# Gated delta-rule layer, then attention layer, each with residual LayerNorm

A Trainium2 kernel in Tile, and a series of changes to it. Each change is traced through the code, then its result is given.

The kernel handles 256 tokens of width 1024. A spine of TensorE projections (`z_first`, `kq_head`, `v_head`, `z_tile`, later `out_half`, `bv`, `b_head`, `bz`) runs in program order, and generator chains for convolution, Gram matrices, block inverses, solves, normalisation and attention are slotted in between its steps. `Pipeline` steps a chain when its modelled `Clock` says the operands are there and the engine is not too far ahead, and lower ranks go first; this fixes the order in which the instructions are written down. Weights stream in as units of 1024 columns, and `high()` on ScalarE and `low()` on VectorE split each into two float32r parts, so a projection other than `z_first` is three matmuls per chunk. Tile derives the semaphores from that written order and gives slots by tag: `x_sb`, `zs` and `V` share tag "x", the `inv` tiles share tags with the LayerNorm rows, and PSUM is two pools of four banks tracked by `free` and `end`.

## The inputs

The reference program's inputs, by name, type and shape:

~~~text
x: float32 [1, 256, 1024]
a_w_in: float32 [1, 1024, 4112]
a_conv_w: float32 [1, 4, 3072]
a_A_log: float32 [1, 8]
a_dt_bias: float32 [1, 8]
a_norm_w: float32 [1, 128]
a_w_out: float32 [1, 1024, 1024]
a_ln_g: float32 [1, 1024]
a_ln_b: float32 [1, 1024]
b_w_kv: float32 [1024, 2048]
b_w_in: float32 [1, 1024, 2048]
b_w_out: float32 [1, 1024, 1024]
b_ln_g: float32 [1, 1024]
b_ln_b: float32 [1, 1024]
~~~

## The kernel

This version passes the check below. Parts that the changes do not touch are left out, as marked.

~~~python
import numpy as np
from contextlib import ExitStack
import concourse.bacc as bacc
import concourse.bass as bass
import concourse.tile as tile
from concourse import mybir
from concourse._compat import with_exitstack
from concourse.bass_utils import run_bass_kernel_spmd
from concourse.masks import make_identity
F32 = mybir.dt.float32
F32R = mybir.dt.float32r
U8 = mybir.dt.uint8
AF = mybir.ActivationFunctionType
ALU = mybir.AluOpType
PSUM = bass.MemoryType.PSUM
DRAM = bass.MemoryType.DRAM
P = 128
T = 256
NT = T // P
D = 1024
KC = D // P
H = 8
ALPHA = 4 ** 0.25
QSCALE = P ** -0.5
RMS_EPS = 1e-6
LN_EPS = 1e-5
NEG = -1e30
NU = 9
NR = 5
NA, NB = 4, 4
RANKS = [0.5, 1.5, 4.5, 6, 8, 8]
AHEAD = 900
STEP = 1
MAXLOW = 3
R_E = 5
R_KQ, R_V, R_Z, R_INV, R_SOLVE, R_ATT, R_BZ = 5, 5, 2, 2, 2, 5, 1
INVERSE = [('gpsimd', 'p'), ('gpsimd', 'p')]
START = 650.0
WARM = 9
SPINE = ([("z", 0)] + [("kq", h) for h in range(8)] + [("v", h) for h in range(4)] + [("z", 1)]
         + [("v", h) for h in range(4, 8)] + [("z", 2), ("z", 3)])
def granules():
    g = []
    for what, i in SPINE:
        if what == "kq":
            g.append((("k", i), "a_w_in", 0, 8, 1024 + i * P, P))
            g.append((("q", i), "a_w_in", 0, 8, i * P, P))
        elif what == "v":
            g.append((("v", i), "a_w_in", 0, 8, 2048 + i * P, P))
        else:
            g.append((("z", i), "a_w_in", 0, 8, 3072 + i * 256, 256))
    def halves(name, w, c0):
        for k in range(2):
            for c in range(2):
                g.append(((name, c, k), w, 4 * k, 4, c0 + c * 512, 512))
    halves("o", "a_w_out", 0)
    for c in range(2):
        for k in range(2):
            g.append((("bv", c, k), "b_w_kv", 4 * k, 4, 1024 + c * 512, 512))
    for h in range(H):
        g.append((("bk", h), "b_w_kv", 0, 8, h * P, P))
        g.append((("bq", h), "b_w_in", 0, 8, h * P, P))
    for h in range(H):
        g.append((("bz", h), "b_w_in", 0, 8, 1024 + h * P, P))
    halves("bo", "b_w_out", 0)
    return g
# ... lines 67 to 86 left out
class Clock:
    def __init__(self, nc):
        self.t = {}
        self.wrote, self.last, self.old = {}, {}, {}
        self.dge, self.dma = 0.0, 3200.0
        self.table = None
        for name in ("tensor", "scalar", "vector", "gpsimd", "sync"):
            setattr(self, name, _Noted(getattr(nc, name), self))
    @staticmethod
    def span(ap):
        step = ap.ap[0][0]
        lo = ap.offset % step if step else ap.offset
        return lo, lo + 1 + sum((n - 1) * abs(s) for s, n in list(ap.ap)[1:])
    @staticmethod
    def size(ap):
        n = 1
        for _, m in list(ap.ap)[1:]:
            n *= m
        return n
    def ready(self, ap, eng=None):
        if not hasattr(ap, "offset"):
            ap = ap[tuple(slice(None) for _ in ap.shape)]
        lo, hi = self.span(ap)
        return max([t + self.latency(e, eng) for a, b, t, e in self.wrote.get(ap.tensor.name, ())
                    if a < hi and lo < b], default=None)
    @staticmethod
    def latency(src, dst):
        if src is None:
            return 0
        if dst == mybir.EngineType.PE:
            return 0 if src == dst else 250
        return 200 if src == mybir.EngineType.PE else 130
    def rotate(self, ring, tile, bufs):
        ring.append(tile.name)
        if len(ring) > bufs + 1:
            self.old[tile.name] = ring[-1 - bufs]
    def note(self, ins):
# ... lines 124 to 145 left out
        else:
            if ins.opcode == "Matmult":
                passes = 4 if reads[0].dtype == F32 and not ins.is_transpose else 1
                m = self.size(reads[1])
                rate = 2.4 if reads[0].dtype == F32 else 2.26
                cost = max(passes * self.size(reads[0]) / rate, min(passes, 2) * m / 1.2 + 2) + 1
                if reads[0].ap[0][1] <= 32:
                    cost = 15
                cost *= 2 if start < 5800 else 1
            elif eng == mybir.EngineType.Activation:
                cost = 80 + 0.833 * n + 1.05 * scalars + 65 * (len(outs) > 1)
                func = {AF.Silu: 1, AF.Exp: 2}.get(getattr(ins, "func", None))
                if func and func != self.table:
                    self.table = func
                    cost += 1280
            elif eng == mybir.EngineType.DVE:
                psum = any(a.tensor.name.startswith("ps_") for a in reads)
                single = ins.opcode in ("TensorCopy", "TensorScalarPtr") and len(reads) - bool(scalars) == 1
                cost = 68 + scalars + n * (6 if ins.opcode == "Reciprocal" else 0.52 if single and not psum else 1.042)
            elif ins.opcode == "TensorTensor":
                cost = 155 + 1.75 * n if ins.outs[0].bass_ap.tensor.name.startswith("inv") else 800 + 190 * n
            else:
                cost = 100 + n
            end = start + cost
            self.t[eng] = end
        for o in outs:
            lo, hi = self.span(o)
            w = self.wrote.setdefault(o.tensor.name, [])
            w[:] = [e for e in w if not (lo <= e[0] and e[1] <= hi)] + [(lo, hi, end, src)]
        for a in outs + reads:
            self.last[a.tensor.name] = max(self.last.get(a.tensor.name, 0.0), end)
class _Noted:
    def __init__(self, eng, clock):
        self._eng, self._clock = eng, clock
    def __getattr__(self, name):
        f = getattr(self._eng, name)
        def call(*args, **kw):
            r = f(*args, **kw)
            self._clock.note(r.ins)
            return r
        return call
class Pipeline:
    ENGINES = {"t": mybir.EngineType.PE, "a": mybir.EngineType.Activation,
               "v": mybir.EngineType.DVE, "p": mybir.EngineType.Pool}
    def __init__(self, clock):
        self.clock, self.chains, self.n, self.ahead = clock, [], 0, AHEAD
        self.others = lambda: []
    def at(self, e):
        return self.clock.t.get(self.ENGINES[e], START)
    def now(self):
        return self.at("t")
    def there(self, ap, e):
        t = self.clock.ready(ap, self.ENGINES[e])
        return t is not None and t <= max(self.now(), self.at(e))
    def idle(self, engines):
        return all(self.at(e) <= self.now() + self.ahead for e in engines if e in "av")
    def can(self, c):
        engines, needs = c[2]
        return self.idle(engines) and all(n() if callable(n) else self.there(n, engines[0]) for n in needs)
    def add(self, gen, rank=5):
        self.n += 1
        self.chains.append([rank, self.n, ("t", ()), gen])
        self.chains.sort(key=lambda c: c[:2])
    def step(self, c):
        need = next(c[3], None)
        if need is None:
            self.chains.remove(c)
        else:
            c[2] = need
    def serve(self):
        def once():
            extra = self.others()
            for c in list(self.chains) + [None]:
                while extra and (c is None or extra[0][0] <= c[0]):
                    _, can, do = extra.pop(0)
                    if can:
                        do()
                        return True
                if c is not None and self.can(c):
                    self.step(c)
                    return True
            return False
        while once():
            pass
    def run(self, steps):
        for _ in steps:
            self.serve()
    def wait(self, until):
        start = self.now()
        while not until():
            self.serve()
            if until():
                break
            self.clock.t[self.ENGINES["t"]] = self.now() + 40
            if self.now() > start + 1e5:
                raise RuntimeError("the chains wait for each other")
    def operands(self, *aps):
        self.wait(lambda: all(self.there(a, "t") for a in aps))
@with_exitstack
def body(ctx, tc, x, xt, cst_in, w0, wp, a_ln_g, a_ln_b, b_ln_g, b_ln_b, out):
# ... lines 246 to 249 left out
    def rot(pool, shape, dtype, tag, name, bufs):
        assert tag in ("raw", "hi", "lo") or free(tag)(), (tag, name)
        t = pool.tile(shape, dtype, tag=tag, name=name, bufs=bufs)
        nc.rotate(rings.setdefault(tag, [bufs]), t, bufs)
        return t
    def free(tag, n=1):
        def test():
            ring = rings.get(tag, [9])
            last = len(ring) - ring[0]
            return all(ring[i] in ended for i in range(max(1, last), max(1, last + n)))
        return test
    def end(*tiles):
        ended.update(getattr(t, "tensor", t).name for t in tiles)
    cst = ctx.enter_context(tc.tile_pool(name="cst", bufs=1))
    act = ctx.enter_context(tc.tile_pool(name="act", bufs=1))
    tmp = ctx.enter_context(tc.tile_pool(name="tmp", bufs=2))
    wraw = ctx.enter_context(tc.tile_pool(name="wraw", bufs=NR))
    whl = ctx.enter_context(tc.tile_pool(name="whl", bufs=NU))
    dram = ctx.enter_context(tc.tile_pool(name="scr", bufs=1, space=DRAM))
    psA = ctx.enter_context(tc.tile_pool(name="psA", bufs=NA, space=PSUM))
    psB = ctx.enter_context(tc.tile_pool(name="psB", bufs=NB, space=PSUM))
    def f32(ap):
        return ap.bitcast(F32)
    def bank(shape, name):
        return rot(psB, [P] + shape, F32, "b", name, NB)
    def acc(name):
        ring = rings.get("a", [9])
        old = ring[-NA] if len(ring) > NA else None
        pipe.wait(lambda: free("a")() and (old is None or nc.last[old] + 150 <= pipe.now() + 50))
        return rot(psA, [P, 512], F32, "a", name, NA)
    def small(name, shape=(P, NT, H)):
        return cst.tile(list(shape), F32, name=name)
    specs, idx = [], {}
    for key, _, _, nk, _, n in granules():
        idx[key] = len(specs)
        specs.append((nk, n))
    units = [(j, s) for j, (nk, n) in enumerate(specs) for s in range(0, nk * n, 1024)]
    first = {}
    for u, (j, s) in enumerate(units):
        first.setdefault(j, u)
    raws, hls, lows_due = {}, {}, []
    n_raw, n_split, n_used = [2], [2], [0]
    def load_raw():
        u = n_raw[0]
        raws[u] = rot(wraw, [P, 1024], F32, "raw", f"raw{u}", NR)
        n_raw[0] += 1
        nc.sync.dma_start(raws[u], wp[u - 2])
    def high():
        u = n_split[0]
        n = specs[units[u][0]][1]
        n_split[0] += 1
        hi = rot(whl, [P, 1024], F32R, "hi", f"hi{u}", NU)
        lo = rot(whl, [P, 1024], F32R, "lo", f"lo{u}", NU)
        hls[u] = [w.rearrange("p (k n) -> p k n", n=n) for w in (hi, lo)]
        nc.scalar.copy(hi, raws[u])
        lows_due.append((u, hi, lo))
    def low():
        u, hi, lo = lows_due.pop(0)
        nc.vector.tensor_sub(lo, raws.pop(u), f32(hi))
        if n_raw[0] < len(units):
            load_raw()
    def rank(u):
        d = u - n_used[0]
        return RANKS[min(d, len(RANKS) - 1)]
    def splits():
        r = []
        if lows_due:
            u, hi, _ = lows_due[0]
            r.append((rank(u), pipe.idle("v") and pipe.there(hi, "v"), low))
        u = n_split[0]
        if u < min(len(units), n_used[0] + NU) and len(lows_due) < MAXLOW:
            free = u < NU + 2 or nc.last[hls[u - NU][1].tensor.name] <= max(pipe.now(), pipe.at("a"))
            r.append((rank(u) + 0.1, free and pipe.idle("a") and pipe.there(raws[u], "a"), high))
        return sorted(r, key=lambda e: e[0])
    class Granule:
        def __init__(self, key):
            self.j = idx[key]
        def __getitem__(self, k):
            n = specs[self.j][1]
            u, k = first[self.j] + k * n // 1024, k % (1024 // n)
            pipe.wait(lambda: n_split[0] - len(lows_due) > u)
            return [w[:, k, :] for w in hls[u]]
    class Chunks:
        def __init__(self, w, kcs):
            self.w, self.kcs = w, kcs
        def __getitem__(self, i):
            return self.w[self.kcs[i]]
    def release(key):
        j = idx[key]
        n_used[0] = max(n_used[0], max(u + 1 for u in range(len(units)) if units[u][0] == j))
    def proj_fm(ps, w, th, tl):
        for kc in range(KC):
            wh, wl = w[kc]
            pipe.operands(wh, wl, th[:, kc, :], tl[:, kc, :])
            nc.tensor.matmul(ps, wh, th[:, kc, :], start=(kc == 0), stop=False)
            nc.tensor.matmul(ps, wh, tl[:, kc, :], start=False, stop=False)
            nc.tensor.matmul(ps, wl, th[:, kc, :], start=False, stop=(kc == KC - 1))
            if kc % STEP == STEP - 1:
                yield
    def proj_tm(ps, w, kcs, t, th, tl, start, stop):
        sl = slice(t * P, (t + 1) * P)
        for i, kc in enumerate(kcs):
            wh, wl = w[i]
            pipe.operands(wh, wl, th[:, kc, sl], tl[:, kc, sl])
            last = i == len(kcs) - 1
            nc.tensor.matmul(ps, th[:, kc, sl], wh, start=(start and i == 0), stop=False)
            nc.tensor.matmul(ps, th[:, kc, sl], wl, start=False, stop=False)
            nc.tensor.matmul(ps, tl[:, kc, sl], wh, start=False, stop=(stop and last))
            if last or i % STEP == STEP - 1:
                yield
    x_sb = act.tile([P, KC, T], F32, tag="x", name="x_sb")
    zraw = act.tile([P, KC, 272], F32, tag="ME", name="zraw")
    xv = x[0].rearrange("(t p) d -> p t d", p=P)
    cst_sb = cst.tile([P, 113], F32, name="cst_sb")
    cw = cst_sb[:, 0:97]
    dtb = cst_sb[:, 97:105].unsqueeze(1)
    alog = cst_sb[:, 105:113].unsqueeze(1)
    pieces = [slice(0, 1), slice(1, 2), slice(2, 4), slice(4, 6), slice(6, 8)]
    for k in pieces:
        nc.sync.dma_start(x_sb[:, k], xt[:, k])
        nc.scalar.dma_start(zraw[:, k], w0[:, k])
    nc.sync.dma_start(cst_sb, cst_in)
    for _ in range(NR):
        load_raw()
    ones = cst.tile([P, P], F32, name="ones")
    nc.vector.memset(ones, 1.0)
    warm = cst.tile([P, 1], F32, name="warm")
    nc.scalar.activation(warm, ones[:, 0:1], AF.Exp)
    ps_warm = acc("ps_warm")
    def keep_warm(n):
        for _ in range(n):
            nc.tensor.matmul(ps_warm[:, 0:P], ones, ones, start=True, stop=True)
    keep_warm(WARM)
    end(ps_warm)
    ident = cst.tile([P, P], F32, name="ident")
    make_identity(tc.nc, ident)
    ups = cst.tile([P, P], F32, name="ups")
    nc.gpsimd.affine_select(ups, ones, pattern=[[1, P]], compare_op=ALU.is_ge, fill=0.0,
                            base=0, channel_multiplier=-1)
    lows = cst.tile([P, P], F32, name="lows")
    nc.gpsimd.affine_select(lows, ones, pattern=[[-1, P]], compare_op=ALU.is_gt, fill=0.0,
                            base=0, channel_multiplier=1)
    qmask = cst.tile([P, T], F32, name="qmask")
# ... lines 393 to 395 left out
    half = cst.tile([P, 16], F32, name="half")
    nc.gpsimd.memset(half, 0.5)
    nhalf = cst.tile([P, 16], F32, name="nhalf")
    nc.gpsimd.memset(nhalf, -0.5)
    mf = cst.tile([P, 4, 16], F32, name="mf")
    for op, base, sign in ((ALU.is_ge, -16, 1), (ALU.is_ge, 31, -1)):
        nc.gpsimd.affine_select(mf, ones[:, 0:64].rearrange("p (a b) -> p a b", a=4) if sign > 0 else mf,
                                pattern=[[-32 * sign, 4], [0, 16]], compare_op=op, fill=0.0,
                                base=base, channel_multiplier=sign)
    for k in range(3):
        nc.gpsimd.tensor_add(mf[:, 3, :], mf[:, 3, :], mf[:, k, :])
    m32 = cst.tile([P, 1, 32], U8, name="m32")
    nc.gpsimd.memset(m32, 0)
    nc.gpsimd.tensor_copy(m32[:, 0, 0:16], mf[:, 3, :])
    blocks = [slice(32 * b, 32 * b + 32) for b in range(4)]
    XI = [cst.tile([P, 8, 32], F32, name=f"XI{g}") for g in range(2)]
    for b in blocks:
        for g in range(2):
            nc.gpsimd.tensor_copy(XI[g][b], ident[b, b].unsqueeze(1).to_broadcast([32, 8, 32]))
    xh = act.tile([P, KC, T], F32R, tag="xh", name="xh")
    xl = act.tile([P, KC, T], F32R, tag="xl", name="xl")
    def x_part(hi, lo, raw):
        yield "a", [raw]
        nc.scalar.copy(hi, raw)
        yield "v", [hi]
        nc.vector.tensor_sub(lo, raw, f32(hi))
    for k in pieces:
        pipe.add(x_part(xh[:, k], xl[:, k], x_sb[:, k]), 0)
    pipe.others = splits
    ME = act.tile([P, H, 2, 384], F32, tag="ME", name="ME")
    M = [ME[:, h, 0, :] for h in range(H)]
    E = [ME[:, h, 1, :] for h in range(H)]
    beta = small("beta")
    bag = cst.tile([P, NT, 16], F32, name="bag")
    gcs = cst.tile([P, 3, H], F32, name="gcs")
    nnw = cst.tile([P, 1], F32, name="nnw")
    n_E, n_D, n_ba = [0], [0], [0]
    def taps():
        yield "v", [cst_sb]
        nc.vector.tensor_scalar_mul(nnw, cw[:, 96:97], -1.0)
    def gates(ps):
        bc = [P, NT, H]
        for t in range(NT):
            yield "v", [ps[t][:, 256:272]]
            nc.vector.tensor_copy(bag[:, t, :], ps[t][:, 256:272])
            n_ba[0] += 1
        y, e, ea = small("gy"), small("ge"), small("ea", (P, 1, H))
        nc.vector.tensor_add(y, bag[:, :, H:16], dtb.to_broadcast(bc))
        nc.vector.scalar_tensor_tensor(e, y, -1.0, y, op0=ALU.mult, op1=ALU.min)
        nc.scalar.activation(e, e, AF.Exp)
# ... lines 446 to 490 left out
    def conv(ps, ft, dst, then=None):
        yield "a", [ps, cst_sb, free("cv")]
        cv = rot(tmp, [P, T], F32, "cv", "cv", 6)
        nc.scalar.activation(cv, ps, AF.Copy, scale=cw[:, 72 + ft:73 + ft])
        for sh in (1, 2, 3):
            k = 3 - sh
            yield "v", [cv]
            nc.vector.scalar_tensor_tensor(cv[:, sh:], ps[:, 0:T - sh], cw[:, 24 * k + ft:24 * k + ft + 1],
                                           cv[:, sh:], op0=ALU.mult, op1=ALU.add)
        end(ps)
        yield "a", [cv, lambda: n_E[0] == H]
        if dst is None:
            nc.scalar.activation(cv, cv, AF.Silu)
        else:
            nc.scalar.activation(dst, cv, AF.Silu)
            end(cv)
        if then is not None:
            yield from then
        return cv
    kq = [act.tile([P, 4, 2, T], F32, tag=f"kq{i}", name=f"kq{i}") for i in range(2)]
    ssk = small("ssk", (P, H, NT))
    ssq = small("ssq", (P, H, NT))
    cneg = small("cneg", (P, H, NT))
    nk = small("nk", (P, H, NT))
    md = dram.tile([2, 8, P + 1, P], F32, name="md")
    td = dram.tile([2, 2, 8, 8, 16, 16], F32, name="td")
    def fl(a):
        return a.rearrange("p h t -> p (h t)")
    def kq_head(h):
        for i, nm in enumerate("kq"):
            ps = acc("ps_kq")
            yield from proj_fm(ps[:, 0:T], Granule((nm, h)), xh, xl)
            release((nm, h))
            dst = kq[h // 4][:, h % 4, i, :]
            pipe.add(conv(ps[:, 0:T], h + (8 if i == 0 else 0), dst, gs_head(h) if i else None), R_KQ)
    def gs_head(h):
        kqh = kq[h // 4][:, h % 4]
        yield "a", [kqh, free("sq")]
        sq = rot(tmp, [P, T], F32, "sq", "sq", 2)
        nc.scalar.activation(sq, kqh[:, 1, :], AF.Square)
        yield "t", [kqh, free("b", 2)]
        g0, g1 = bank([2, T], "ps_g0"), bank([2, T], "ps_g1")
        nc.tensor.matmul(g0, kqh[:, 0, 0:P], kqh, start=True, stop=True)
        nc.tensor.matmul(g1[:, :, 0:P], kqh[:, 0, P:T], kqh[:, :, P:T], start=True, stop=True)
        yield "t", [sq]
        for t in range(NT):
            nc.tensor.matmul(g1[:, 0, P + t:P + t + 1], sq[:, t * P:(t + 1) * P], ones[:, 0:1],
                             start=True, stop=True)
        end(sq)
        yield "v", [g0, g1, E[h]]
        for t, gt in enumerate((g0, g1)):
            if t:
                nc.vector.tensor_copy(ssq[:, h, :], g1[:, 0, P:P + NT])
            jk = rot(tmp, [P, P], F32, "jk", "jk", 2)
            end(jk)
            nc.vector.tensor_tensor_reduce(jk, gt[:, 0, 0:P], ident, op0=ALU.mult, op1=ALU.add,
                                           accum_out=ssk[:, h, t:t + 1], scale=1.0, scalar=0.0)
        cn = cneg[:, h, :]
        yield "v", [ssk[:, h, :]]
        nc.vector.tensor_scalar_add(ssk[:, h, :], ssk[:, h, :], RMS_EPS)
        yield "v", [ssk[:, h, :]]
        nc.vector.reciprocal(cn, ssk[:, h, :])
        yield "v", [cn]
        nc.vector.scalar_tensor_tensor(cn, cn, -1.0, beta[:, :, h], op0=ALU.mult, op1=ALU.mult)
        yield "v", [cn]
        for gt, sl, t in ((g0, slice(0, 2 * P), 0), (g1, slice(2 * P, 3 * P), 1)):
            w = sl.stop - sl.start
            nc.vector.scalar_tensor_tensor(ME[:, h, :, sl], gt[:, :, 0:w], cn[:, t:t + 1],
                                           E[h][:, sl].unsqueeze(1).to_broadcast([P, 2, w]),
                                           op0=ALU.mult, op1=ALU.mult)
        end(g0, g1)
        yield "p", [M[h]]
        dst = md[h // 4].rearrange("(t h) j i -> h j t i", t=NT)[h % 4, 0:P]
        nc.gpsimd.dma_start(dst, bass.AP(tensor=M[h].tensor, offset=M[h].offset,
                                         ap=[M[h].ap[0], [256, 2], [1, P]]))
        n_md[h // 4] += 1
        if n_md[h // 4] == 4:
            pipe.add(inverse(h // 4), R_INV)
    n_md = [0, 0]
    n_gs = [0]
    TR = {}
    n_inv = [0, 0]
    def inverse(grp):
        inv = act.tile([64, 4, 16, 16], F32, tag="ag" if grp == 0 else "ab", name=f"inv{grp}")
        mb, tr, prod = inv[:, 0], inv[:, 1:3], inv[:, 3]
        blk = md[grp, 0, 0:16, 0:16]
        nc.gpsimd.dma_start(mb, bass.AP(tensor=blk.tensor, offset=blk.offset,
                                        ap=[[16 * (P + 1), 64]] + list(blk.ap)))
        nc.gpsimd.tensor_tensor(fl(nk)[:, 8 * grp:8 * grp + 8], fl(ssk)[:, 8 * grp:8 * grp + 8],
                                half[:, 0:8], op=ALU.pow)
        n_gs[0] += 1
        T = act.tile([P, 2048], F32, tag=f"kq{grp}", name=f"TR{grp}")
        nc.gpsimd.memset(T, 0.0)
        RR = TR[grp] = T[:, 0:1024].rearrange("p (q c) -> p q c", q=8)
        TC = T[:, 1024:1536].rearrange("p (w q c) -> p w q c", w=2, q=8)
        T64 = T[0:64, 1536:2048].rearrange("p (q c) -> p q c", q=8)
        t16 = tr[:, 0]
        nc.gpsimd.memset(t16, 0.0)
        nc.gpsimd.memset(t16.rearrange("p a b -> p (a b)")[:, 0::17], 1.0)
        eng, e = INVERSE[grp]
        eng = getattr(nc, eng)
        yield e, [inv]
        for j in range(15):
            m, r = 15 - j, j + 1
            eng.tensor_mul(prod[:, 0:m, 0:r], mb[:, j, r:16].unsqueeze(2).to_broadcast([64, m, r]),
                           t16[:, j, 0:r].unsqueeze(1).to_broadcast([64, m, r]))
            eng.tensor_add(t16[:, r:16, 0:r], t16[:, r:16, 0:r], prod[:, 0:m, 0:r])
            if j in (4, 9):
                yield e, [t16]
        eng.tensor_copy(tr[:, 1], t16.rearrange("p a b -> p b a"))
        yield "p", [inv]
        nc.gpsimd.dma_start(td[grp].rearrange("w q b r c -> (q b) w (r c)"),
                            tr.rearrange("p w r c -> p w (r c)"))
        yield "p", [td[grp]]
        for b in range(8):
            nc.sync.dma_start(TC.rearrange("p w q c -> p (w q) c")[16 * b:16 * b + 16, :, 16 * (b % 2):16 * (b % 2) + 16],
                              td[grp].rearrange("w q b r c -> b r (w q) c")[b])
        def ms(q):
            return M[4 * grp + q % 4][:, 256 * (q // 4):256 * (q // 4) + P]
        b0, b1, b2, b3 = blocks
        hi, lo = slice(0, 64), slice(64, P)
        yield "t", [TC, free("b")]
        ps = bank([8, 32], "ps_x")
        for q in range(8):
            for b in blocks:
                nc.tensor.matmul(ps[b, q, :], ms(q)[b, b], TC[b, 0, q, :], start=True, stop=True)
        yield "v", [ps, XI[grp]]
        nc.vector.copy_predicated(XI[grp], m32.to_broadcast([P, 8, 32]), ps)
        end(ps)
        yield "t", [XI[grp], free("b")]
        ps = bank([2, 8, 32], "ps_y")
        for q in range(8):
            for b in blocks:
                nc.tensor.matmul(ps[b, 0, q, :], TC[b, 1, q, :], XI[grp][b, q, :], start=True, stop=True)
            for b in blocks:
                nc.tensor.matmul(ps[b, 1, q, :], XI[grp][b, q, :], TC[b, 1, q, :], start=True, stop=True)
        yield "a", [ps]
        nc.scalar.copy(TC, ps)
        end(ps)
        yield "t", [TC, free("b")]
        for b in blocks:
            nc.gpsimd.tensor_copy(RR[b, :, b], TC[b, 1])
            if b.start < 64:
                nc.gpsimd.tensor_copy(T64[b, :, b], TC[b, 0])
        ps = bank([8, 32], "ps_x5")
        for q in range(8):
            for r, c in ((b1, b0), (b3, b2)):
                nc.tensor.matmul(ps[r, q, :], ms(q)[c, r], TC[c, 0, q, :], start=True, stop=True)
        yield "a", [ps, free("X")]
        X = rot(tmp, [P, 8, 32], F32, "X", "X5", 2)
        for r in (b1, b3):
            nc.scalar.copy(X[r], ps[r])
        end(ps)
        yield "t", [X, free("b")]
        ps = bank([2, 8, 32], "ps_y5")
        for q in range(8):
            nc.tensor.matmul(ps[b1, 0, q, :], TC[b1, 1, q, :], X[b1, q, :], start=True, stop=True)
            for r, c in ((b1, b0), (b3, b2)):
                nc.tensor.matmul(ps[c, 1, q, :], X[r, q, :], TC[r, 1, q, :], start=True, stop=True)
        end(X)
        yield "v", [ps]
        nc.vector.tensor_copy(T64[b1, :, b0], ps[b1, 0])
        nc.vector.tensor_copy(RR[b2, :, b3], ps[b2, 1])
        nc.scalar.copy(RR[b0, :, b1], ps[b0, 1])
        end(ps)
        yield "t", [T64, free("b")]
        ps = bank([8, 64], "ps_x6")
        for q in range(8):
            nc.tensor.matmul(ps[lo, q, :], ms(q)[hi, lo], T64[:, q, :], start=True, stop=True)
        yield "a", [ps, free("X")]
        X = rot(tmp, [P, 8, 64], F32, "X", "X6", 2)
        nc.scalar.copy(X[lo], ps[lo])
        end(ps)
        yield "t", [X[lo], RR, free("b")]
# ... lines 665 to 673 left out
    W = act.tile([P, 2, NT, 4, P], F32, tag="W", name="W")
    n_v = [0, 0]
    def v_head(h):
        ps = acc("ps_v")
        yield from proj_fm(ps[:, 0:T], Granule(("v", h)), xh, xl)
        release(("v", h))
        pipe.add(v_rest(h, ps[:, 0:T]), R_V)
    def v_rest(h, ps):
        vt = yield from conv(ps, 16 + h, None)
        yield "t", [vt, lambda: n_gs[0] > h // 4, free("b")]
        ps = bank([NT, P], "ps_vt")
        for t in range(NT):
            nc.tensor.transpose(ps[:, t, :], vt[:, t * P:(t + 1) * P], ident)
        end(vt)
        yield "a", [ps, nk[:, h, :]]
        for t in range(NT):
            nc.scalar.activation(W[:, h // 4, t, h % 4, :], ps[:, t, :], AF.Copy, scale=nk[:, h, t:t + 1])
        end(ps)
        n_v[h // 4] += 1
    zs = act.tile([P, NT, D], F32, tag="x", name="zs")
    def z_tile(c, t):
        ps = acc("ps_z")
        yield from proj_tm(ps[:, 0:256], Granule(("z", c)), range(KC), t, xh, xl, True, True)
        if t:
            release(("z", c))
        pipe.add(z_rest(ps, c, t), R_Z)
    def z_rest(ps, c, t):
        yield "a", [ps[:, 0:256], lambda: n_E[0] == H]
        nc.scalar.activation(zs[:, t, c * 256:(c + 1) * 256], ps[:, 0:256], AF.Silu)
        end(ps)
    sso = small("sso", (P, H, NT))
    eq = small("eq", (P, H, NT))
    rs = small("rs", (P, NT, H))
    o_hl = {}
    n_ro = [0]
    n_s3 = [0, 0]
    n_og = [[0, 0], [0, 0]]
    def solve(grp):
        RR = TR[grp]
        Wg = W[:, grp]
        hs = range(4 * grp, 4 * grp + 4)
        nw = nnw
        yield "v", []
        nc.vector.tensor_scalar(fl(eq)[:, 8 * grp:8 * grp + 8], fl(ssq)[:, 8 * grp:8 * grp + 8],
                                RMS_EPS, RMS_EPS * P, op0=ALU.add, op1=ALU.mult)
        yield "t", [RR[:, 0:4], Wg[:, 0], lambda: n_v[grp] == 4, free("Z"), free("b")]
        Z = rot(tmp, [P, 2, 4, P], F32, "Z", "Z", 1)
        o_hl[grp] = act.tile([P, 4, 2, T], F32R, tag=f"kq{grp}", name=f"o{grp}")
        ps = bank([4, P], "ps_s1")
        for i in range(4):
            nc.tensor.matmul(ps[:, i, :], RR[:, i, :], Wg[:, 0, i, :], start=True, stop=True)
        yield "a", [ps]
        nc.scalar.copy(Z[:, 0], ps)
        end(ps)
        yield "t", [Z[:, 0], free("b")]
        ps = bank([4, P], "ps_s2")
        for i, h in enumerate(hs):
            nc.tensor.matmul(ps[:, i, :], M[h][:, P:2 * P], Z[:, 0, i, :], start=True, stop=True)
        pipe.add(read_out(grp, 0, hs, Wg, Z, nw), R_SOLVE)
        yield "v", [ps]
        nc.vector.tensor_add(Wg[:, 1], ps, Wg[:, 1])
        end(ps)
        yield "t", [Wg[:, 1], free("b")]
        ps = bank([4, P], "ps_s3")
        for i in range(4):
            nc.tensor.matmul(ps[:, i, :], RR[:, 4 + i, :], Wg[:, 1, i, :], start=True, stop=True)
        n_s3[grp] = 1
        yield "a", [ps]
        nc.scalar.copy(Z[:, 1], ps)
        end(ps)
        yield from read_out(grp, 1, hs, Wg, Z, nw)
    def read_out(grp, t, hs, Wg, Z, nw):
# ... lines 746 to 757 left out
        for i, h in enumerate(hs):
            jk = rot(tmp, [P, P], F32, "jk2", "jk2", 4)
            end(jk)
            nc.scalar.activation(jk, ps[:, i, :], AF.Square, accum_out=sso[:, h, t:t + 1])
        a = rs[:, t, 4 * grp:4 * grp + 4]
        yield "v", [sso[:, h, t:t + 1] for h in hs] + [eq]
        nc.vector.scalar_tensor_tensor(a, sso[:, 4 * grp:4 * grp + 4, t], 1.0 / P, eq[:, 4 * grp:4 * grp + 4, t],
                                       op0=ALU.mult, op1=ALU.add)
        nc.gpsimd.tensor_tensor(a, a, nhalf[:, 0:4], op=ALU.pow)
        yield "v", [a, free("og")]
        og = rot(tmp, [P, 4, P], F32, "og", "og", 2)
        for i, h in enumerate(hs):
            nc.vector.scalar_tensor_tensor(og[:, i, :], ps[:, i, :], rs[:, t, h:h + 1],
                                           zs[:, t, h * P:(h + 1) * P], op0=ALU.mult, op1=ALU.mult)
        end(ps)
        yield "t", [og, free("b")]
        ps = bank([4, P], "ps_og")
        for i in range(4):
            nc.tensor.transpose(ps[:, i, :], og[:, i, :], ident)
        end(og)
        yield "a", [ps, lambda: n_s3[grp]]
        dh, dl = (o_hl[grp][:, :, w, t * P:(t + 1) * P] for w in range(2))
        nc.scalar.activation(dh, ps, AF.Copy, scale=nw)
# ... lines 781 to 783 left out
    def z_first():
        ps = [acc("ps_z")[:, 0:272] for _ in range(NT)]
        for kc in range(KC):
            for t in range(NT):
                xs = x_sb[:, kc, t * P:(t + 1) * P]
                pipe.operands(xs, zraw[:, kc])
                nc.tensor.matmul(ps[t], xs, zraw[:, kc], start=(kc == 0), stop=(kc == KC - 1))
            yield
        release(("z", 0))
        pipe.add(gates(ps), 0)
        for t in range(NT):
            pipe.add(z_keep(ps[t], t), 1)
    def z_keep(ps, t):
        z = zs[:, t, 0:256]
        yield "a", [ps[:, 0:256]]
        nc.scalar.copy(z, ps[:, 0:256])
        yield "a", [lambda: n_ba[0] == NT]
        end(ps)
        yield "a", [z, lambda: n_E[0] == H]
        nc.scalar.activation(z, z, AF.Silu)
    pipe.add(taps(), 3)
    pipe.run(z_first())
    for what, i in SPINE[1:]:
        if what == "kq":
            pipe.run(kq_head(i))
        elif what == "v":
            pipe.run(v_head(i))
        else:
            for t in range(NT):
                pipe.run(z_tile(i, t))
    def out_half(name, k, ps, t, c, th, tl):
        key = (name, c, k)
        yield from proj_tm(ps[t, c], Granule(key), range(4), t, th, tl, k == 0, k == 1)
        if t:
            release(key)
    def ln(ps, cuts, res, t, dst, done, n=None):
        yield "v", [lambda: len(late)]
        r, dst = late[res][:, t, :], late[dst][:, t, :]
        st = rot(tmp, [P, 4, 6], F32, "st", "st", 4)
        mv = rot(tmp, [P, 3], F32, "mv", "mv", 4)
        for i, (p, c) in enumerate(ps):
            yield "v", [lambda: n is None or i < n[0], p, r[:, c]]
            nc.vector.scalar_tensor_tensor(r[:, c], r[:, c], ALPHA, p, op0=ALU.mult, op1=ALU.add)
            end(p)
            yield "v", [r[:, c]]
            nc.vector.bn_stats(st[:, i, :], r[:, c])
        yield "v", [st[:, 0:len(ps), :]]
        nc.vector.bn_aggr(mv[:, 0:2], st[:, 0:len(ps), :])
        nc.vector.tensor_scalar_add(mv[:, 2:3], mv[:, 1:2], LN_EPS)
        nc.gpsimd.tensor_tensor(mv[:, 2:3], mv[:, 2:3], nhalf[:, 0:1], op=ALU.pow)
        for i in range(len(cuts) + 1):
            if i < len(cuts):
                c = cuts[i]
                yield "v", [mv[:, 0:2], late["g"]]
                nc.vector.scalar_tensor_tensor(r[:, c], r[:, c], mv[:, 0:1], late["g"][:, c],
                                               op0=ALU.subtract, op1=ALU.mult)
            if i:
                c = cuts[i - 1]
                yield "v", [mv[:, 2:3], late["b"]]
                nc.vector.scalar_tensor_tensor(dst[:, c], r[:, c], mv[:, 2:3], late["b"][:, c],
                                               op0=ALU.mult, op1=ALU.add)
                pipe.add(done(c), 1)
    halfs = [slice(0, 512), slice(512, 1024)]
    ps_y = {}
    pipe.wait(lambda: sum(n_og[0]) == 2)
    class Heads:
        def __init__(self, w):
            self.w = w
        def __getitem__(self, i):
            _, kc, sl = i
            return o_hl[self.g][:, kc, self.w, sl]
# ... lines 855 to 861 left out
    def late_tiles():
        yield "p", [lambda: n_ro[0] == 4]
        tile = act.tile([P, 3, 2048], F32, tag="ME", name="late")
# ... lines 865 to 867 left out
        late["x1"] = act.tile([P, NT, D], F32, tag="W", name="x1")
        nc.sync.dma_start(late["res"], xv)
        late["g"] = act.tile([P, D], F32, tag="ag", name="ag")
        late["b"] = act.tile([P, D], F32, tag="ab", name="ab")
        nc.sync.dma_start(late["g"], a_ln_g.to_broadcast([P, D]))
        nc.sync.dma_start(late["b"], a_ln_b.to_broadcast([P, D]))
    pipe.add(late_tiles(), 0)
    pipe.wait(lambda: n_og[1][0])
    x1h = act.tile([P, KC, T], F32R, tag="xh", name="x1h")
    x1l = act.tile([P, KC, T], F32R, tag="xl", name="x1l")
    n_x1 = [0]
    def x1_done(t):
        def done(c):
            x1 = late["x1"]
            yield "t", [x1[:, t, c], free("b")]
            ps = bank([4, P], "ps_t1")
            for k in range(4):
                kk = c.start // P + k
                nc.tensor.transpose(ps[:, k, :], x1[:, t, kk * P:(kk + 1) * P], ident)
            yield "a", [ps]
            dh, dl = (w[:, c.start // P:c.stop // P, t * P:(t + 1) * P] for w in (x1h, x1l))
            nc.scalar.copy(dh, ps)
            nc.vector.tensor_sub(dl, ps, f32(dh))
            end(ps)
            n_x1[0] += 1
        return done
    oh.g = ol.g = 1
    for t in range(NT):
        pipe.wait(lambda: n_og[1][t])
        for c in range(2):
            pipe.run(out_half("o", 1, ps_y, t, c, oh, ol))
        pipe.add(ln([(ps_y[t, c], halfs[c]) for c in range(2)], halfs, "res", t, "x1", x1_done(t)), 2 + t)
    V = act.tile([P, NT, D], F32, tag="x", name="V")
    def bv(t, c):
        ps = acc("ps_bv")
        for k in range(2):
            yield from proj_tm(ps, Granule(("bv", c, k)), range(4 * k, 4 * k + 4), t, x1h, x1l, k == 0, k == 1)
            if t:
                release(("bv", c, k))
        pipe.add(bv_rest(ps, t, c), R_Z)
    def bv_rest(ps, t, c):
        yield "a", [ps]
        nc.scalar.copy(V[:, t, c * 512:(c + 1) * 512], ps)
        end(ps)
    n_ot, n_ex = [0] * H, [0]
    def b_head(h):
        ps = acc("ps_bkq").rearrange("p (i t) -> p i t", i=2)
        for i, nm in enumerate(("bk", "bq")):
            yield from proj_fm(ps[:, i, :], Granule((nm, h)), x1h, x1l)
            release((nm, h))
        pipe.add(attn(h, ps), R_ATT)
    def attn(h, ps):
# ... lines 920 to 955 left out
        PT = rot(tmp, [P, 3, P], F32, "PT", "PT", 2)
# ... lines 957 to 967 left out
    o2 = [act.tile([P, 4, 2, T], F32R, tag=f"kq{g}", name=f"o2{g}") for g in range(2)]
    n_o2 = [0]
    def bz(h):
        ps = acc("ps_bz")
        yield from proj_fm(ps[:, 0:T], Granule(("bz", h)), x1h, x1l)
        release(("bz", h))
        pipe.add(bz_rest(h, ps), R_BZ)
# ... lines 975 to 987 left out
    for t in range(NT):
        need = 2 * t + 2
        pipe.wait(lambda: n_x1[0] >= need)
        for c in range(2):
            pipe.run(bv(t, c))
    for h in range(H):
        pipe.run(b_head(h))
    late["g"] = act.tile([P, D], F32, tag="ag", name="bg")
    late["b"] = act.tile([P, D], F32, tag="ab", name="bb")
# ... lines 997 to 1000 left out
    def y_done(t):
        def done(c):
            yield "p", [late["y"][:, t, c]]
            nc.sync.dma_start(out[0, t * P:(t + 1) * P, c], late["y"][:, t, c])
        return done
    pipe.wait(lambda: n_o2[0] >= 4)
    o_hl.update({0: o2[0], 1: o2[1]})
    oh.g = ol.g = 0
# ... lines 1009 to 1012 left out
    def out_part(ps, k, t, cols):
        c, lo = cols.start // 512, cols.start % 512
        w = Granule(("bo", c, k))
        w = [[g[:, lo:lo + cols.stop - cols.start] for g in w[kc]] for kc in range(4)]
        oh.g = ol.g = k
        yield from proj_tm(ps, w, range(4), t, oh, ol, k == 0, k == 1)
    ps_y = [acc("ps_y2") for _ in range(2)]
    for k in range(2):
        pipe.wait(lambda: n_o2[0] >= 4 * k + 4)
        for c in range(2):
            pipe.run(out_part(ps_y[c], k, 0, halfs[c]))
# ... lines 1024 to 1027 left out
    for i in range(3):
        for k in range(2):
            pipe.run(out_part(ps_y[i], k, 1, ends[i]))
        n_y[0] += 1
    pipe.wait(lambda: not pipe.chains)
ORDER = ["x", "xt", "cst", "w0", "wp", "a_ln_g", "a_ln_b", "b_ln_g", "b_ln_b"]
def kernel(**inputs):
    laid = packed(inputs)
    arrays = {f"in_{n}_dram": np.ascontiguousarray(laid[n]) for n in ORDER}
    nc = bacc.Bacc("TRN2", target_bir_lowering=False, num_devices=1)
    aps = [nc.dram_tensor(f"in_{n}_dram", laid[n].shape, mybir.dt.from_np(laid[n].dtype),
                          kind="ExternalInput").ap() for n in ORDER]
    out = nc.dram_tensor("out_0_dram", (1, T, D), F32, kind="ExternalOutput").ap()
    with tile.TileContext(nc) as tc:
        body(tc, *aps, out)
    r = run_bass_kernel_spmd(nc, [arrays], core_ids=[0])
    return r.results[0]["out_0_dram"]
~~~

## The check

Each version is built for the chip and then run in the instruction-level simulator with its race detector on. The run must end, and the outputs must be finite and agree with the reference within bounds. A version can fail by a data race (a PSUM bank conflict among them), a semaphore race, a deadlock, NaN or inf, wrong values, a read of memory that it has not written, or a refusal by the build. The simulator fills memory that was never written with NaN and refuses most reads of bytes that still belong to an earlier tile. Tile gives a tile its slot at its first write; tiles of one tag take their slots in the order in which the code first writes them, while other ready work may be reordered; a deadlock over slots is found when the kernel is built.

## Change 1, to the kernel above

~~~diff
--- before.py
+++ after.py
@@ -288,12 +288,13 @@
     for u, (j, s) in enumerate(units):
         first.setdefault(j, u)
     raws, hls, lows_due = {}, {}, []
-    n_raw, n_split, n_used = [2], [2], [0]
+    n_raw, n_split, n_used = [2], [3], [0]
     def load_raw():
         u = n_raw[0]
         raws[u] = rot(wraw, [P, 1024], F32, "raw", f"raw{u}", NR)
         n_raw[0] += 1
-        nc.sync.dma_start(raws[u], wp[u - 2])
+        for c in [slice(0, 512), slice(512, 1024)] if u == 2 else [slice(0, 1024)]:
+            nc.sync.dma_start(raws[u][:, c], wp[u - 2][:, c])
     def high():
         u = n_split[0]
         n = specs[units[u][0]][1]
@@ -364,12 +365,13 @@
     cw = cst_sb[:, 0:97]
     dtb = cst_sb[:, 97:105].unsqueeze(1)
     alog = cst_sb[:, 105:113].unsqueeze(1)
-    pieces = [slice(0, 1), slice(1, 2), slice(2, 4), slice(4, 6), slice(6, 8)]
+    pieces = [slice(0, 1), slice(1, 2), slice(2, 3), slice(3, 5), slice(5, 7), slice(7, 8)]
     for k in pieces:
         nc.sync.dma_start(x_sb[:, k], xt[:, k])
         nc.scalar.dma_start(zraw[:, k], w0[:, k])
+    load_raw()
     nc.sync.dma_start(cst_sb, cst_in)
-    for _ in range(NR):
+    for _ in range(NR - 1):
         load_raw()
     ones = cst.tile([P, P], F32, name="ones")
     nc.vector.memset(ones, 1.0)
@@ -421,6 +423,14 @@
         nc.vector.tensor_sub(lo, raw, f32(hi))
     for k in pieces:
         pipe.add(x_part(xh[:, k], xl[:, k], x_sb[:, k]), 0)
+    def first_split():
+        for c in (slice(0, 512), slice(512, 1024)):
+            yield from x_part(first_hl[0][:, c], first_hl[1][:, c], raws[2][:, c])
+        raws.pop(2)
+        load_raw()
+    first_hl = [rot(whl, [P, 1024], F32R, w, f"{w}2", NU) for w in ("hi", "lo")]
+    hls[2] = [w.rearrange("p (k n) -> p k n", n=P) for w in first_hl]
+    pipe.add(first_split(), 0.5)
     pipe.others = splits
     ME = act.tile([P, H, 2, 384], F32, tag="ME", name="ME")
     M = [ME[:, h, 0, :] for h in range(H)]
~~~

The first weight unit is loaded in two halves ahead of cst_sb and split by its own chain, first_split, while x arrives in six pieces instead of five. Two things are to be checked: whether both halves of raws[2] are read before its slot passes to a later raw tile, and whether every x_part read of x_sb comes before z_keep writes zs in that slot.

`load_raw` brings `raws[2]` in as two DMAs of 512 columns, and units 2 to 6 fill the NR = 5 slots. `n_split` starts at 3, so `high()` and `low()` never touch unit 2. `first_split` alone reads it, one `nc.scalar.copy` and one `nc.vector.tensor_sub` per half, and reaches `raws.pop(2)` and `load_raw()` after the fourth read. Unit 7 is the first to reuse a slot. Even if `low()` asks for it first, a tile gives up its slot only after all its readers, and those of `raws[2]` need only its DMAs and `hi2` and `lo2`, the first tiles of their tags. `pipe.operands(wh, wl, th[:, kc, :], tl[:, kc, :])` holds the projection until each chunk is written.

`x_sb` and `zs` share tag "x" in a pool with `bufs=1`. The six pieces cover chunks 0 to 7 once, giving 12 reads in `x_part` beside 16 matmuls in `z_first`. Each needs the DMAs and `xh`, `xl` or a `ps_z` bank, never `zs`. The slot is released after all 28, so `nc.scalar.copy(z, ps[:, 0:256])` follows them; the `x_part` copies, of rank 0, are written ahead of it on ScalarE, and no circle forms.

Verdict: it passes the check.

Result: the version passed the check.

## Change 2, to the kernel above

~~~diff
--- before.py
+++ after.py
@@ -34,7 +34,7 @@
 MAXLOW = 3
 R_E = 5
 R_KQ, R_V, R_Z, R_INV, R_SOLVE, R_ATT, R_BZ = 5, 5, 2, 2, 2, 5, 1
-INVERSE = [('gpsimd', 'p'), ('gpsimd', 'p')]
+INVERSE = [('gpsimd', 'p'), ('vector', 'v')]
 START = 650.0
 WARM = 9
 SPINE = ([("z", 0)] + [("kq", h) for h in range(8)] + [("v", h) for h in range(4)] + [("z", 1)]
@@ -188,7 +188,7 @@
     ENGINES = {"t": mybir.EngineType.PE, "a": mybir.EngineType.Activation,
                "v": mybir.EngineType.DVE, "p": mybir.EngineType.Pool}
     def __init__(self, clock):
-        self.clock, self.chains, self.n, self.ahead = clock, [], 0, AHEAD
+        self.clock, self.chains, self.n, self.ahead, self.steps = clock, [], 0, AHEAD, 0
         self.others = lambda: []
     def at(self, e):
         return self.clock.t.get(self.ENGINES[e], START)
@@ -229,7 +229,11 @@
             pass
     def run(self, steps):
         for _ in steps:
+            self.steps += 1
             self.serve()
+    def later(self):
+        n, t = self.steps, self.now()
+        return lambda: self.steps > n or self.now() > t + 300
     def wait(self, until):
         start = self.now()
         while not until():
@@ -288,7 +292,7 @@
     for u, (j, s) in enumerate(units):
         first.setdefault(j, u)
     raws, hls, lows_due = {}, {}, []
-    n_raw, n_split, n_used = [2], [2], [0]
+    n_raw, n_split, n_used = [2], [3], [0]
     def load_raw():
         u = n_raw[0]
         raws[u] = rot(wraw, [P, 1024], F32, "raw", f"raw{u}", NR)
@@ -318,7 +322,7 @@
             r.append((rank(u), pipe.idle("v") and pipe.there(hi, "v"), low))
         u = n_split[0]
         if u < min(len(units), n_used[0] + NU) and len(lows_due) < MAXLOW:
-            free = u < NU + 2 or nc.last[hls[u - NU][1].tensor.name] <= max(pipe.now(), pipe.at("a"))
+            free = u < NU + 3 or nc.last[hls[u - NU][1].tensor.name] <= max(pipe.now(), pipe.at("a"))
             r.append((rank(u) + 0.1, free and pipe.idle("a") and pipe.there(raws[u], "a"), high))
         return sorted(r, key=lambda e: e[0])
     class Granule:
@@ -414,11 +418,13 @@
             nc.gpsimd.tensor_copy(XI[g][b], ident[b, b].unsqueeze(1).to_broadcast([32, 8, 32]))
     xh = act.tile([P, KC, T], F32R, tag="xh", name="xh")
     xl = act.tile([P, KC, T], F32R, tag="xl", name="xl")
+    n_x = [0]
     def x_part(hi, lo, raw):
         yield "a", [raw]
         nc.scalar.copy(hi, raw)
         yield "v", [hi]
         nc.vector.tensor_sub(lo, raw, f32(hi))
+        n_x[0] += 1
     for k in pieces:
         pipe.add(x_part(xh[:, k], xl[:, k], x_sb[:, k]), 0)
     pipe.others = splits
@@ -429,7 +435,7 @@
     bag = cst.tile([P, NT, 16], F32, name="bag")
     gcs = cst.tile([P, 3, H], F32, name="gcs")
     nnw = cst.tile([P, 1], F32, name="nnw")
-    n_E, n_D, n_ba = [0], [0], [0]
+    n_E, n_D, n_ba, n_k0 = [0], [0], [0], [0]
     def taps():
         yield "v", [cst_sb]
         nc.vector.tensor_scalar_mul(nnw, cw[:, 96:97], -1.0)
@@ -513,13 +519,29 @@
     cneg = small("cneg", (P, H, NT))
     nk = small("nk", (P, H, NT))
     md = dram.tile([2, 8, P + 1, P], F32, name="md")
-    td = dram.tile([2, 2, 8, 8, 16, 16], F32, name="td")
+    td = dram.tile([2, 2, 8, P, 32], F32, name="td")
+    def zeros():
+        yield "p", [qmask]
+        for g in range(2):
+            nc.gpsimd.dma_start(td[g].rearrange("w q p c -> (w q p c)").rearrange("(p k n) -> p k n", p=P, n=P),
+                                qmask[:, 0:P].unsqueeze(1).to_broadcast([P, 4, P]))
     def fl(a):
         return a.rearrange("p h t -> p (h t)")
+    def first_k(ps):
+        w = raws.pop(2).rearrange("p (k n) -> p k n", n=P)
+        for kc in range(KC):
+            pipe.operands(w[:, kc], x_sb[:, kc])
+            nc.tensor.matmul(ps, w[:, kc], x_sb[:, kc], start=(kc == 0), stop=(kc == KC - 1))
+            yield
+        n_k0[0] = 1
+        load_raw()
     def kq_head(h):
         for i, nm in enumerate("kq"):
             ps = acc("ps_kq")
-            yield from proj_fm(ps[:, 0:T], Granule((nm, h)), xh, xl)
+            if (nm, h) == ("k", 0):
+                yield from first_k(ps[:, 0:T])
+            else:
+                yield from proj_fm(ps[:, 0:T], Granule((nm, h)), xh, xl)
             release((nm, h))
             dst = kq[h // 4][:, h % 4, i, :]
             pipe.add(conv(ps[:, 0:T], h + (8 if i == 0 else 0), dst, gs_head(h) if i else None), R_KQ)
@@ -580,7 +602,6 @@
                                 half[:, 0:8], op=ALU.pow)
         n_gs[0] += 1
         T = act.tile([P, 2048], F32, tag=f"kq{grp}", name=f"TR{grp}")
-        nc.gpsimd.memset(T, 0.0)
         RR = TR[grp] = T[:, 0:1024].rearrange("p (q c) -> p q c", q=8)
         TC = T[:, 1024:1536].rearrange("p (w q c) -> p w q c", w=2, q=8)
         T64 = T[0:64, 1536:2048].rearrange("p (q c) -> p q c", q=8)
@@ -599,12 +620,14 @@
                 yield e, [t16]
         eng.tensor_copy(tr[:, 1], t16.rearrange("p a b -> p b a"))
         yield "p", [inv]
-        nc.gpsimd.dma_start(td[grp].rearrange("w q b r c -> (q b) w (r c)"),
-                            tr.rearrange("p w r c -> p w (r c)"))
+        for odd in range(2):
+            to = td[grp, :, :, 16 * odd:16 * odd + 16, 16 * odd:16 * odd + 16]
+            for w in range(2):
+                nc.sync.dma_start(bass.AP(tensor=to.tensor, offset=to.offset + 8 * P * 32 * w,
+                                          ap=[[1024, 32], [32, 16], [1, 16]]), tr[odd::2, w])
+        nc.gpsimd.memset(T, 0.0)
         yield "p", [td[grp]]
-        for b in range(8):
-            nc.sync.dma_start(TC.rearrange("p w q c -> p (w q) c")[16 * b:16 * b + 16, :, 16 * (b % 2):16 * (b % 2) + 16],
-                              td[grp].rearrange("w q b r c -> b r (w q) c")[b])
+        nc.sync.dma_start(TC.rearrange("p w q c -> p (w q) c"), td[grp].rearrange("w q p c -> p (w q) c"))
         def ms(q):
             return M[4 * grp + q % 4][:, 256 * (q // 4):256 * (q // 4) + P]
         b0, b1, b2, b3 = blocks
@@ -612,6 +635,8 @@
         yield "t", [TC, free("b")]
         ps = bank([8, 32], "ps_x")
         for q in range(8):
+            if q == 4:
+                yield "t", [pipe.later()]
             for b in blocks:
                 nc.tensor.matmul(ps[b, q, :], ms(q)[b, b], TC[b, 0, q, :], start=True, stop=True)
         yield "v", [ps, XI[grp]]
~~~

The first k projection uses unsplit operands, the second inverse moves to VectorE, and td becomes a full-width layout that one DMA loads into TC. Two things are to be checked: whether every element of td[grp] which that DMA reads has been written, and whether all reads of x_sb by x_part and first_k come before z_keep writes zs in the same slot.

`td` is now `[2, 2, 8, P, 32]`, so `td[grp]` holds 2 × 8 × 128 × 32 = 65,536 elements. `inverse` writes it with four DMAs, over `odd` and `w`, each of pattern `[[1024, 32], [32, 16], [1, 16]]`, or 8,192 elements. They fill the two diagonal 16 × 16 blocks of every 32 × 32 block, 32,768 elements in all. The other half is left to `zeros()`, which the diff defines and never hands to `pipe.add`; the lines left out are unchanged and the kernel above has no `zeros`, and a generator that is not stepped issues nothing. `yield "p", [td[grp]]` does not help, since `ready` is content with the writes that exist. The load into `TC` then reads all 65,536 elements, half of them never written and so NaN in the simulator.

Before its first write of `zs`, `z_keep` still waits only for `ps[:, 0:256]`; no condition tests `n_k0` or `n_x`. Still, the slot of tag "x" passes to `zs` only after every reader of `x_sb`, and `first_k` needs `raws[2]`, `x_sb` and the fourth of NA = 4 banks, not `zs`. That place holds; the unwritten half of `td` decides.

Verdict: it produces NaN or inf.

Result: the version produced NaN or inf.

~~~text
NonfiniteError: td_169 has 32768 nan elements, 50%
~~~

## Change 3, to the kernel above

~~~diff
--- before.py
+++ after.py
@@ -188,7 +188,7 @@
     ENGINES = {"t": mybir.EngineType.PE, "a": mybir.EngineType.Activation,
                "v": mybir.EngineType.DVE, "p": mybir.EngineType.Pool}
     def __init__(self, clock):
-        self.clock, self.chains, self.n, self.ahead = clock, [], 0, AHEAD
+        self.clock, self.chains, self.n, self.ahead, self.steps = clock, [], 0, AHEAD, 0
         self.others = lambda: []
     def at(self, e):
         return self.clock.t.get(self.ENGINES[e], START)
@@ -229,7 +229,11 @@
             pass
     def run(self, steps):
         for _ in steps:
+            self.steps += 1
             self.serve()
+    def later(self):
+        n = self.steps
+        return lambda: self.steps > n
     def wait(self, until):
         start = self.now()
         while not until():
@@ -288,7 +292,7 @@
     for u, (j, s) in enumerate(units):
         first.setdefault(j, u)
     raws, hls, lows_due = {}, {}, []
-    n_raw, n_split, n_used = [2], [2], [0]
+    n_raw, n_split, n_used = [2], [3], [0]
     def load_raw():
         u = n_raw[0]
         raws[u] = rot(wraw, [P, 1024], F32, "raw", f"raw{u}", NR)
@@ -318,7 +322,7 @@
             r.append((rank(u), pipe.idle("v") and pipe.there(hi, "v"), low))
         u = n_split[0]
         if u < min(len(units), n_used[0] + NU) and len(lows_due) < MAXLOW:
-            free = u < NU + 2 or nc.last[hls[u - NU][1].tensor.name] <= max(pipe.now(), pipe.at("a"))
+            free = u < NU + 3 or nc.last[hls[u - NU][1].tensor.name] <= max(pipe.now(), pipe.at("a"))
             r.append((rank(u) + 0.1, free and pipe.idle("a") and pipe.there(raws[u], "a"), high))
         return sorted(r, key=lambda e: e[0])
     class Granule:
@@ -429,7 +433,7 @@
     bag = cst.tile([P, NT, 16], F32, name="bag")
     gcs = cst.tile([P, 3, H], F32, name="gcs")
     nnw = cst.tile([P, 1], F32, name="nnw")
-    n_E, n_D, n_ba = [0], [0], [0]
+    n_E, n_D, n_ba, n_k0 = [0], [0], [0], [0]
     def taps():
         yield "v", [cst_sb]
         nc.vector.tensor_scalar_mul(nnw, cw[:, 96:97], -1.0)
@@ -516,10 +520,21 @@
     td = dram.tile([2, 2, 8, 8, 16, 16], F32, name="td")
     def fl(a):
         return a.rearrange("p h t -> p (h t)")
+    def first_k(ps):
+        w = raws.pop(2).rearrange("p (k n) -> p k n", n=P)
+        for kc in range(KC):
+            pipe.operands(w[:, kc], x_sb[:, kc])
+            nc.tensor.matmul(ps, w[:, kc], x_sb[:, kc], start=(kc == 0), stop=(kc == KC - 1))
+            yield
+        n_k0[0] = 1
+        load_raw()
     def kq_head(h):
         for i, nm in enumerate("kq"):
             ps = acc("ps_kq")
-            yield from proj_fm(ps[:, 0:T], Granule((nm, h)), xh, xl)
+            if (nm, h) == ("k", 0):
+                yield from first_k(ps[:, 0:T])
+            else:
+                yield from proj_fm(ps[:, 0:T], Granule((nm, h)), xh, xl)
             release((nm, h))
             dst = kq[h // 4][:, h % 4, i, :]
             pipe.add(conv(ps[:, 0:T], h + (8 if i == 0 else 0), dst, gs_head(h) if i else None), R_KQ)
@@ -612,6 +627,8 @@
         yield "t", [TC, free("b")]
         ps = bank([8, 32], "ps_x")
         for q in range(8):
+            if q == 4:
+                yield "t", [pipe.later()]
             for b in blocks:
                 nc.tensor.matmul(ps[b, q, :], ms(q)[b, b], TC[b, 0, q, :], start=True, stop=True)
         yield "v", [ps, XI[grp]]
@@ -620,6 +637,8 @@
         yield "t", [XI[grp], free("b")]
         ps = bank([2, 8, 32], "ps_y")
         for q in range(8):
+            if q in (2, 4, 6):
+                yield "t", [pipe.later()]
             for b in blocks:
                 nc.tensor.matmul(ps[b, 0, q, :], TC[b, 1, q, :], XI[grp][b, q, :], start=True, stop=True)
             for b in blocks:
@@ -644,6 +663,8 @@
         yield "t", [X, free("b")]
         ps = bank([2, 8, 32], "ps_y5")
         for q in range(8):
+            if q == 4:
+                yield "t", [pipe.later()]
             nc.tensor.matmul(ps[b1, 0, q, :], TC[b1, 1, q, :], X[b1, q, :], start=True, stop=True)
             for r, c in ((b1, b0), (b3, b2)):
                 nc.tensor.matmul(ps[c, 1, q, :], X[r, q, :], TC[r, 1, q, :], start=True, stop=True)
@@ -795,7 +816,7 @@
             pipe.add(z_keep(ps[t], t), 1)
     def z_keep(ps, t):
         z = zs[:, t, 0:256]
-        yield "a", [ps[:, 0:256]]
+        yield "a", [ps[:, 0:256], lambda: n_k0[0]]
         nc.scalar.copy(z, ps[:, 0:256])
         yield "a", [lambda: n_ba[0] == NT]
         end(ps)
~~~

The first k projection multiplies raws[2] by x_sb directly, z_keep waits for n_k0, and inverse yields between groups of matmuls through pipe.later(). Two things are to be checked: whether each pipe.later() condition can come true wherever the spine stands when inverse reaches it, and whether all reads of x_sb by x_part and first_k come before zs is written in its slot.

`steps` rises once per pass of the loop in `run`, and `serve()` follows, so each `later()` asks for one more pass. An `inverse` has five. Inside the spine, passes wait on `acc`, `Granule` and `operands`, which `conv`, `z_keep`, `z_rest`, `x_part`, `high` and `low` supply. `conv` ends its psA bank only after it has a `cv` slot, and with six slots `v_head(6)` is the first to need one back from a `v_rest`. `v_rest` asks `inverse` for `n_gs`, raised before the first `later()`, and may wait behind the psB bank that an `inverse` holds across a `later()`. The spine asks for the bank of `v_head(6)` at `z_tile(3, 0)`, 88 passes behind `v_head(0)`, and the ten `later()` waits of both inverses take at most ten passes. The first wait for a finished `inverse` is `pipe.wait(lambda: sum(n_og[0]) == 2)`, after the spine. Behind `kq_head(3)` stand 176 passes of three 256-column matmuls, 60 µs on the clock; behind `kq_head(7)`, 112 passes, 38 µs. An `inverse` has 12 µs of Pool work and three serial DMA legs, each with a fixed cost of 2 µs on the Trainium skill's DMA page, so passes remain for all five.

`z_keep` waits for `n_k0[0]`, set after the eighth matmul of `first_k`. That projection takes the fourth psA tile, after `ps_warm` and two `ps_z`, with NA = 4, so it needs nothing from `z_keep`. The `x_part` reads need only DMAs, `xh` and `xl`. The slot of `x_sb` is released after all its readers, and `zs` follows.

Verdict: it passes the check.

Result: the version passed the check.

## Change 4, on top of change 1

~~~diff
--- before.py
+++ after.py
@@ -163,7 +163,7 @@
                 single = ins.opcode in ("TensorCopy", "TensorScalarPtr") and len(reads) - bool(scalars) == 1
                 cost = 68 + scalars + n * (6 if ins.opcode == "Reciprocal" else 0.52 if single and not psum else 1.042)
             elif ins.opcode == "TensorTensor":
-                cost = 155 + 1.75 * n if ins.outs[0].bass_ap.tensor.name.startswith("inv") else 800 + 190 * n
+                cost = 155 + 1.75 * n if n > 16 or ins.outs[0].bass_ap.tensor.name.startswith("inv") else 800 + 190 * n
             else:
                 cost = 100 + n
             end = start + cost
@@ -279,6 +279,7 @@
         return rot(psA, [P, 512], F32, "a", name, NA)
     def small(name, shape=(P, NT, H)):
         return cst.tile(list(shape), F32, name=name)
+    n_md = [0, 0]
     specs, idx = [], {}
     for key, _, _, nk, _, n in granules():
         idx[key] = len(specs)
@@ -421,6 +422,8 @@
         nc.scalar.copy(hi, raw)
         yield "v", [hi]
         nc.vector.tensor_sub(lo, raw, f32(hi))
+        n_x[0] += raw.tensor.name == x_sb.tensor.name
+    n_x = [0]
     for k in pieces:
         pipe.add(x_part(xh[:, k], xl[:, k], x_sb[:, k]), 0)
     def first_split():
@@ -576,16 +579,12 @@
         n_md[h // 4] += 1
         if n_md[h // 4] == 4:
             pipe.add(inverse(h // 4), R_INV)
-    n_md = [0, 0]
     n_gs = [0]
     TR = {}
     n_inv = [0, 0]
     def inverse(grp):
         inv = act.tile([64, 4, 16, 16], F32, tag="ag" if grp == 0 else "ab", name=f"inv{grp}")
         mb, tr, prod = inv[:, 0], inv[:, 1:3], inv[:, 3]
-        blk = md[grp, 0, 0:16, 0:16]
-        nc.gpsimd.dma_start(mb, bass.AP(tensor=blk.tensor, offset=blk.offset,
-                                        ap=[[16 * (P + 1), 64]] + list(blk.ap)))
         nc.gpsimd.tensor_tensor(fl(nk)[:, 8 * grp:8 * grp + 8], fl(ssk)[:, 8 * grp:8 * grp + 8],
                                 half[:, 0:8], op=ALU.pow)
         n_gs[0] += 1
@@ -711,11 +710,13 @@
         yield "a", [ps[:, 0:256], lambda: n_E[0] == H]
         nc.scalar.activation(zs[:, t, c * 256:(c + 1) * 256], ps[:, 0:256], AF.Silu)
         end(ps)
+        n_z.add((c, t))
     sso = small("sso", (P, H, NT))
     eq = small("eq", (P, H, NT))
     rs = small("rs", (P, NT, H))
     o_hl = {}
     n_ro = [0]
+    n_z = set()
     n_s3 = [0, 0]
     n_og = [[0, 0], [0, 0]]
     def solve(grp):
@@ -774,7 +775,7 @@
         nc.vector.scalar_tensor_tensor(a, sso[:, 4 * grp:4 * grp + 4, t], 1.0 / P, eq[:, 4 * grp:4 * grp + 4, t],
                                        op0=ALU.mult, op1=ALU.add)
         nc.gpsimd.tensor_tensor(a, a, nhalf[:, 0:4], op=ALU.pow)
-        yield "v", [a, free("og")]
+        yield "v", [a, free("og"), lambda: {(2 * grp, t), (2 * grp + 1, t)} <= n_z]
         og = rot(tmp, [P, 4, P], F32, "og", "og", 2)
         for i, h in enumerate(hs):
             nc.vector.scalar_tensor_tensor(og[:, i, :], ps[:, i, :], rs[:, t, h:h + 1],
@@ -805,12 +806,13 @@
             pipe.add(z_keep(ps[t], t), 1)
     def z_keep(ps, t):
         z = zs[:, t, 0:256]
-        yield "a", [ps[:, 0:256]]
+        yield "a", [ps[:, 0:256], lambda: n_x[0] == len(pieces)]
         nc.scalar.copy(z, ps[:, 0:256])
         yield "a", [lambda: n_ba[0] == NT]
         end(ps)
         yield "a", [z, lambda: n_E[0] == H]
         nc.scalar.activation(z, z, AF.Silu)
+        n_z.add((0, t))
     pipe.add(taps(), 3)
     pipe.run(z_first())
     for what, i in SPINE[1:]:
@@ -902,11 +904,13 @@
             n_x1[0] += 1
         return done
     oh.g = ol.g = 1
+    n_yo = [[0], [0]]
     for t in range(NT):
         pipe.wait(lambda: n_og[1][t])
+        pipe.add(ln([(ps_y[t, c], halfs[c]) for c in range(2)], halfs, "res", t, "x1", x1_done(t), n_yo[t]), 2 + t)
         for c in range(2):
             pipe.run(out_half("o", 1, ps_y, t, c, oh, ol))
-        pipe.add(ln([(ps_y[t, c], halfs[c]) for c in range(2)], halfs, "res", t, "x1", x1_done(t)), 2 + t)
+            n_yo[t][0] += 1
     V = act.tile([P, NT, D], F32, tag="x", name="V")
     def bv(t, c):
         ps = acc("ps_bv")
~~~

The change adds n_x and n_z waits around x_sb and zs, starts the ln chains earlier behind n_yo, and takes the DMA from md out of the start of inverse. Two things are to be checked: whether the n_x and n_z conditions order the accesses to zs and can always be met, and whether mb holds the diagonal blocks of md[grp] when inverse multiplies by it.

`n_x[0] += raw.tensor.name == x_sb.tensor.name` counts the six pieces of `x_sb` and skips the two halves of `raws[2]`; `len(pieces)` is 6, and `x_part` never needs `zs`. `n_z` gains `(0, t)` from `z_keep` and `(c, t)` for c = 1 to 3 from `z_rest`. `read_out` reads columns 512·grp to 512·grp + 511, two chunks of 256, and waits for exactly those two pairs. `z_rest` waits for its bank and `n_E`, not for `read_out`, so both conditions order `zs` and can be met.

`mb` is `inv[:, 0]`, and `inv` is local to `inverse`. The diff deletes `blk` and the `nc.gpsimd.dma_start(mb, ...)` that copied the diagonal blocks of `md[grp]`. From the `act.tile` call to the loop every line is printed, and the only writes to `inv` are two memsets of `t16`, which is `inv[:, 1]`. Those memsets satisfy `yield e, [inv]`, because `ready` takes any overlapping write. At j = 0, m = 15 and r = 1, so `eng.tensor_mul` reads `mb[:, 0, 1:16]`: 15 elements on each of 64 partitions, none written. Group 0, four heads earlier, meets this first.

Verdict: it reads memory that it has not written, or goes out of bounds.

Result: the version read memory that it had not written, or went out of bounds.

~~~text
RuntimeError: Attempt to read data for sbuf tensor inv0_843 (id: 122) accessed memory that's uninitialized
~~~
